# A change to a kernel

A Trainium2 kernel in Tile. Each change is traced through the code before it is run; then its result is given, and at the end why.

## The inputs

From the reference program:

~~~python
D_MODEL = 1024
BATCH = 1
SEQ = 256
DEPTH = 1
HEAD_DIM = 64
N_HEADS_DIL = 8
N_HEADS_MOBA = 8
N_HEADS_SELF = N_HEADS_DIL + N_HEADS_MOBA
DIL_WIDTH = N_HEADS_DIL * HEAD_DIM
MOBA_WIDTH = N_HEADS_MOBA * HEAD_DIM
MIX_WIDTH = DIL_WIDTH + MOBA_WIDTH
DILATION_PAIRS = ((128, 1), (512, 4), (2048, 16))
MOBA_BLOCK = 256
MOBA_TOPK = 3
MOBA_QCHUNK = 16
N_BUCKETS = 32
MAX_DISTANCE = 2048
N_MEM = 256
N_HEADS_MEM = 4
HEAD_DIM_MEM = D_MODEL // N_HEADS_MEM
D_FF = 2816
CONV_WIDTH = 3
EPS = 1e-6
NEG_INF = -1e30
DEPTH_2 = 2
GRID_W = 64
CTX_LEN = 256
N_Q_HEADS = 8
N_KV_HEADS = 2
GQA_GROUP = N_Q_HEADS // N_KV_HEADS
HEAD_DIM_2 = 128
ATTN_WIDTH = N_Q_HEADS * HEAD_DIM_2
KV_WIDTH = N_KV_HEADS * HEAD_DIM_2
ROPE_THETA = 10000.0
ROPE_FREQS = HEAD_DIM_2 // 4
Q_BLOCK = 128
ATTN_SCALE = 1.0 / math.sqrt(HEAD_DIM_2)
GMLP_WIDTH = D_MODEL
GMLP_GROUPS = 4
GMLP_GROUP_DIM = GMLP_WIDTH // GMLP_GROUPS
CHUNK = 128
CONV_WIDTH_2 = D_MODEL
CONV_KERNEL = 31
N_BRANCHES = 3
def setup_inputs(seed=0):
    out = dict(first_inputs(seed))
    for name, value in second_inputs(seed + 1).items():
        if name != "x":
            out[name + "_2"] = value
    return out
def setup_inputs(seed=0):
    import zlib
    import numpy as np
    out = dict(_drawn_inputs(seed))
    spreads = {}
    factors = {'g_out_dil': 4.975,
     'g_out_moba': 4.935,
     'g_cross': 8.0,
     'g_mem': 8.0,
     'g_ffn': 4.575,
     'conv_b': 6.783,
     'ctx_2': 2.95,
     'q_norm_g_2': 8.0,
     'k_norm_g_2': 8.0,
     'conv_b_2': 7.782,
     'conv_norm_b_2': 8.0}
    for name, (base, spread) in spreads.items():
        noise = np.random.default_rng([zlib.crc32(name.encode()), seed]).standard_normal(out[name].shape)
        drawn = base * np.exp(spread * noise) if base else spread * noise
        out[name] = __import__('jax').numpy.asarray(drawn.astype(out[name].dtype))
    for name, factor in factors.items():
        out[name] = (out[name] * factor).astype(out[name].dtype)
    return out
~~~

## The kernel

This version passes the check below. Parts that the changes do not touch are left out, as marked.

~~~python
import math
from contextlib import ExitStack, nullcontext
from itertools import chain, islice
import numpy as np
import concourse.bass as bass
import concourse.tile as tile
from concourse import mybir
F32 = mybir.dt.float32
F32R = mybir.dt.float32r
BF16 = mybir.dt.bfloat16
AF = mybir.ActivationFunctionType
OP = mybir.AluOpType
AX = mybir.AxisListType
P = 128
T = 256
D = 1024
KD = D // P
EPS = 1e-6
NEG = -1e30
D_FF = 2816
NFF = D_FF // P
NREL = 383
TAPS = 31
PAD = 15
ADA = {"atta": (6, 1), "attb": (6, 1), "omem": (10, 1), "ffn": (18, 1), "down": (28, 1), "L0ma": (40, 2),
       **{f"L0{n}{f}": (96, 2) for n in ("ff", "fg") for f in range(4) if n + str(f) not in ("ff0", "fg3")},
       "L1ff1": (96, 2)}
PACE = (8, 7)
AT = (1, 0, 4)
SDP = (4, 4)
ATT = (8, 5)
FILL = 300
ORDER = (1, 0)
POST_LOW = 600
FF_LOW = 300
BOTH = 4
SC_LOW = 300
VC_LOW = 200
EARLY = (2, 4)
TOKENS_LOW = 300
TAIL_WARM = 12
BY_DMA = ("L1sdp",)
LAST = (1, 1, 1, 1, 1, 1, 1, 1, 2, 2)
CN_LOW = 300
FIRST = (2, 2, 2, 1, 2, 2, 2, 1, 2, 2)
def _panels(w):
    k, c = w.shape
    return w.reshape(k // P, P, c // P, P).transpose(2, 1, 0, 3)
def _pair(a, b):
    out = np.zeros((P, 2, KD, P), a.dtype)
    out[:, 0, : a.shape[1]] = a
    out[:, 1, : b.shape[1]] = b
    return out.reshape(P, 2 * KD * P)
def _wide(w, half):
    k = w.reshape(KD, P, w.shape[1])[:, :, half * 512 : (half + 1) * 512].transpose(1, 0, 2)
    return [np.ascontiguousarray(k[:, 4 * j : 4 * j + 4]).reshape(P, 2048) for j in range(2)]
def _seq(w):
    p = _panels(w)
    return [_pair(p[i], p[i + 1]) for i in range(0, len(p), 2)]
def _zip(a, b):
    pa, pb = _panels(a), _panels(b)
    return [_pair(x, y) for x, y in zip(pa, pb)]
def _stream(a):
    cs = []
    wi = a["w_in"][0]
    qa, ka, va, qb, kb, vb = (wi[:, i * 512 : (i + 1) * 512] for i in range(6))
    cs += _zip(qa, ka) + _wide(va, 0)
    cs += _zip(qb, kb) + _wide(vb, 0)
    wkv = a["w_kv_mem"][0]
    cs += _seq(wkv[:, :D]) + _wide(wkv[:, D:], 0) + _wide(wkv[:, D:], 1)
    p = _panels(a["w_out"][0])
    for half in (slice(0, 4), slice(4, 8)):
        for i in (0, 4):
            cs.append(_pair(*(np.concatenate([p[i + j][:, half], p[i + j + 1][:, half]], 1) for j in (0, 2))))
    cs += _seq(a["w_q_mem"][0]) + _seq(a["w_o_mem"][0])
    cs += _zip(a["w_gate"][0], a["w_up"][0])
    p = _panels(a["w_down"][0])
    for i in range(0, KD, 2):
        for k in range(0, NFF, 8):
            cs.append(_pair(p[i][:, k : k + 8], p[i + 1][:, k : k + 8]))
    for l in range(2):
        w = a["w_in_2"][l]
        q, k, v = w[:, :1024], w[:, 1024:1280], w[:, 1280:1536]
        gu, gv = w[:, 1536:2560], w[:, 2560:3584]
        ca, cb = w[:, 3584:4608], w[:, 4608:5632]
        ga, gg, gc = (w[:, 5632 + i * D : 5632 + (i + 1) * D] for i in range(3))
        cs += _zip(ca, cb)
        cs += _wide(gv, 0) + _wide(gv, 1) + _seq(gu)
        gm = _zip(a["w_gmlp_o_2"][l], gg)
        cs += gm[:4] if l else gm
        cs += _seq(k)
        cs.append(np.ascontiguousarray(v.reshape(KD, P, 256).transpose(1, 0, 2)).reshape(P, 2048))
        cs += _seq(q)
        cs += gm[4:] if l else []
        gc = _seq(gc)
        cs += gc[: EARLY[l]] + _zip(a["w_attn_o_2"][l], ga) + gc[EARLY[l] :]
        cs += _seq(a["w_conv_o_2"][l])
        wide = lambda w: _wide(w, 0) + _wide(w, 1)
        out = wide if l else _seq
        cs += out(a["w_out_2"][l])
        for f in range(4):
            cs += _seq(a["w_ff1_2"][l][:, f * D : (f + 1) * D])
            cs += out(a["w_ff2_2"][l][f * D : (f + 1) * D])
    return cs
VEC = {}
def _vectors(a):
    cols, at = [], 0
    def put(name, v):
        nonlocal at
        c = np.ascontiguousarray(v.reshape(-1, P).T)
        VEC[name] = at
        at += c.shape[1]
        cols.append(c)
    for n in ("g_mix", "g_out_dil", "g_out_moba", "g_cross", "g_mem", "g_ffn", "g_final"):
        put(n, a[n].reshape(-1))
    for j in range(3):
        put(f"cw{j}", a["conv_w"][0, j])
    put("cb", a["conv_b"][0])
    for l in range(2):
        for n in ("mix_pre_g", "mix_post_g", "ffn_pre_g", "ffn_post_g", "q_norm_g", "k_norm_g",
                  "gmlp_norm_g", "conv_b", "conv_norm_g", "conv_norm_b", "ada_b"):
            put(f"{n}{l}", a[n + "_2"][l])
        for j in range(TAPS):
            put(f"tap{l}_{j}", a["conv_w_2"][l, j])
    VEC["_n"] = at
    return np.ascontiguousarray(np.concatenate(cols, 1))
def _consts():
    d = 255 - np.arange(NREL)
    n = np.maximum(d, 0)
    nf = np.maximum(n, 1).astype(np.float32)
    large = 16 + (np.log(nf / np.float32(16)) / np.float32(math.log(128.0)) * np.float32(16)).astype(np.int32)
    bucket = np.where(n < 16, n, np.minimum(large, 31))
    onehot = np.zeros((32, NREL + 1), np.float32)
    onehot[bucket, np.arange(NREL)] = 1
    cnt = (d >= 0) * ((d <= 128) * 1.0 + (d % 4 == 0) + (d % 16 == 0))
    add = np.zeros((16, NREL + 1), np.float32)
    add[:8, :NREL] = np.where(cnt > 0, np.log(np.maximum(cnt, 1)), NEG)
    add[8:, :NREL] = np.where(d >= 0, 0.0, NEG)
    pos = np.arange(T)
    inv = (np.float32(10000.0) ** (-np.arange(32, dtype=np.float32) / np.float32(32))).astype(np.float32)
    ang = np.concatenate([(pos // 64).astype(np.float32)[:, None] * inv,
                          (pos % 64).astype(np.float32)[:, None] * inv], -1)
    cos, sin = np.cos(ang).T, np.sin(ang).T
    big = np.concatenate([np.eye(P), np.eye(P)[::-1], np.concatenate([cos, cos]), np.concatenate([sin, -sin])], 1)
    return onehot, add, big.astype(np.float32)
def _fm(x):
    return np.ascontiguousarray(x.reshape(T, KD, P).transpose(2, 1, 0)).reshape(P, KD * T)
def pack(a):
    out = {}
    cs = _stream(a)
    ws = np.empty((len(cs), P, 2048), np.float32)
    for i, c in enumerate(cs):
        ws[i] = c
    out["ws"] = ws
    ada = a["ada_w_2"]
    out["ada"] = np.ascontiguousarray(ada.transpose(0, 2, 1)).reshape(96, P, D)
    out["c"] = np.stack([a["c_ctx_2"].reshape(D), a["c_2"].reshape(D)])
# ... lines 158 to 165 left out
    def __init__(self, tiles, joint):
        self.tiles, self.joint = tiles, joint
    def at(self, k, s=1):
        return self.tiles[k][:, s, :] if self.joint else self.tiles[k // 2][:, k % 2, :]
    def f32(self, k, s=1):
        return self.at(k, s).bitcast(F32)
class Build:
    def __init__(self, tc, ctx, aps):
        self.tc, self.nc = tc, tc.nc
        self.a = aps
        pool = lambda name, bufs, space=None: ctx.enter_context(
            tc.tile_pool(name=name, bufs=bufs, **({"space": space} if space else {})))
# ... lines 178 to 182 left out
        self.pm = pool("pmm", 6, bass.MemoryType.PSUM)
# ... lines 184 to 191 left out
    def phase(self, slots, panels, raw, whole):
        if self.ph:
            self.ph.close()
        self.ph = ExitStack()
        pool = lambda name, bufs: self.ph.enter_context(
            self.tc.tile_pool(name=self.name(name), bufs=bufs, reuse_waits="tile"))
        self.sp, self.wp, self.rp, self.whole = pool("slots", slots), pool("panels", panels), pool("raw", raw), whole
    def low(self, n=100000):
        return self.tc.high_priority(offset=-n)
    def name(self, s):
        self.uid += 1
        return f"{self.stage}_{s}{self.uid}"
    def slot(self, dt=F32):
        return self.sp.tile([P, 2, T], dt, name=self.name("s"), tag="s")
    def xslot(self):
        return self.xp.tile([P, 2, T], F32, name=self.name("x"), tag="x", bufs=KD)
    def side(self, tag, bufs=2, dt=F32):
        return self.tp.tile([P, 2, T], dt, name=self.name(tag), tag=tag, bufs=bufs)
    def temp(self):
        return self.tp.tile([P, 2, T], F32, name=self.name("t"), tag="t")
    def tiny(self, n):
        return self.sm.tile([P, n], F32, name=self.name("y"), tag=f"y{n}")
    def psum(self):
        return self.pm.tile([P, 2, T], F32, name=self.name("pm"), tag="pm")
    def patt(self):
        return self.psum().rearrange("p s t -> p (s t)")
    def paux(self):
        return self.px.tile([P, 512], F32, name=self.name("px"), tag="px")
    def act(self, n, joint, dt=F32):
        return Act([self.slot(dt) for _ in range(n if joint else n // 2)], joint)
    def vec(self, name, k=0, n=1):
        o = VEC[name] + k
        return self.vecs[:, o : o + n]
    def panels(self, nk=KD, again=None):
# ... lines 226 to 228 left out
        if self.whole:
            raw = self.rp.tile([P, 2048], F32, name=self.name("raw"), tag="raw")
# ... lines 231 to 235 left out
        else:
            for h in range(2):
                raw = self.rp.tile([P, 1024], F32, name=self.name("raw"), tag="raw")
# ... lines 239 to 243 left out
        for i, raw in enumerate(raws):
            wh = self.wp.tile([P, 1024], F32R, name=self.name("wh"), tag="wh")
            wl = self.wp.tile([P, 1024], F32R, name=self.name("wl"), tag="wl")
# ... lines 247 to 258 left out
    def slot_panels(self, into):
        nc, out = self.nc, []
        for h in range(2):
            raw = self.rp.tile([P, 1024], F32, name=self.name("raw"), tag="raw")
# ... lines 263 to 271 left out
    def work(self, n):
        while n and self.jobs:
            with self.tc.issue_after(self.anchor.ins):
                if next(self.jobs[0], self) is self:
                    self.jobs.pop(0)
            n -= 1
    def mm(self, ps, panel, act, s=1, k0=0, nk=KD, first=True, last=True):
        hi, lo = act
        wh, wl = panel
        for k in range(nk):
            a, b = wh[:, k * P : (k + 1) * P], wl[:, k * P : (k + 1) * P]
            x, y = (hi.tiles[k], lo.tiles[k]) if s is None else (hi.at(k0 + k, s), lo.at(k0 + k, s))
            self.nc.tensor.matmul(ps, a, x, start=first and k == 0, stop=False)
            self.nc.tensor.matmul(ps, a, y, start=False, stop=False)
            self.mm_last = self.nc.tensor.matmul(ps, b, x, start=False, stop=last and k == nk - 1)
    def mm_outer(self, n, act):
        pss, ps = [self.psum() for _ in range(n)], [self.panels() for _ in range(n)]
        for k in range(KD):
            for bank, two in zip(pss, ps):
                for j, w in enumerate(two):
                    c = slice(k * P, (k + 1) * P)
                    self.mm(bank[:, j, :], [t[:, c] for t in w], act, k0=k, nk=1, first=k == j == 0, last=k == KD - 1 and j > 0)
        return pss
    def mm_tok(self, ps, panels, width, act, s, tt, first=True, last=True):
        hi, lo = act
        per = 1024 // width
        for k in range(KD):
            wh, wl = panels[k // per]
            c = slice((k % per) * width, (k % per + 1) * width)
            x = hi.at(k, s)[:, tt * P : (tt + 1) * P]
            y = lo.at(k, s)[:, tt * P : (tt + 1) * P]
            self.nc.tensor.matmul(ps, x, wh[:, c], start=first and k == 0, stop=False)
            self.nc.tensor.matmul(ps, y, wh[:, c], start=False, stop=False)
            self.mm_last = self.nc.tensor.matmul(ps, x, wl[:, c], start=False, stop=last and k == KD - 1)
    def split(self, hi, lo, src, scale=None):
        nc = self.nc
        if scale is None:
            a = nc.scalar.copy(hi, src)
            b = nc.vector.tensor_tensor(lo, src, hi.bitcast(F32), OP.subtract)
            return a, b
        else:
            nc.scalar.activation(hi, src, AF.Copy, scale=scale)
            nc.vector.scalar_tensor_tensor(lo, src, scale, hi.bitcast(F32), OP.mult, OP.subtract)
    def behind(self, ins):
        return self.tc.issue_after(ins.ins) if ins is not None else nullcontext()
    def stt(self, out, a, s, b, op0=OP.mult, op1=OP.mult):
        return self.nc.vector.scalar_tensor_tensor(out, a, s, b, op0, op1)
    def add(self, out, a, b):
        self.nc.gpsimd.tensor_tensor(out, a, b, OP.add)
    def acc(self, engine=None):
        return {"t": None, "n": 0, "last": None, "engine": engine or self.nc.gpsimd}
    def acc_add(self, acc, ap):
        if acc["last"] is not None:
            if acc["t"] is None:
                acc["t"] = acc["last"]
            else:
                if acc["n"] == 1:
                    t = self.st.tile([P, 2, T], F32, name=self.name("acc"), tag="acc", bufs=2)
# ... lines 330 to 335 left out
    def acc_sq(self, acc, src, t=None):
        t = self.temp() if t is None else t
        self.nc.scalar.activation(t, src, AF.Square)
        self.acc_add(acc, t)
    def acc_views(self, acc, joint, s):
        ts = [t for t in (acc["t"], acc["last"]) if t is not None]
        return [t[:, s, :] for t in ts] if joint else [t[:, h, :] for t in ts for h in range(2)]
    def total(self, views):
        ps = self.paux()[:, :T]
        for i, v in enumerate(views):
            self.pe = self.nc.tensor.matmul(ps, self.ones, v, start=i == 0, stop=i == len(views) - 1)
        return ps
    def warm(self, n):
        px = self.paux()[:, :P]
        with self.behind(self.pe):
            for _ in range(n):
                self.nc.tensor.matmul(px, self.ones, self.ones, start=True, stop=True)
    def warm_on(self, tiles, n):
        px = self.paux()[:, :P]
        for t in tiles:
            for _ in range(n):
                self.nc.tensor.matmul(px, self.ones, t[:, :P], start=True, stop=True)
    def rstd(self, ps, n, eps=None):
        r = self.st.tile([P, T], F32, name=self.name("rstd"), tag="rstd", bufs=5)
        self.nc.scalar.activation(r, ps, AF.Sqrt, bias=self.eps if eps is None else eps, scale=1.0 / n)
        self.nc.vector.reciprocal(r, r)
        return r
    def norm_stat(self, acc, n, joint=False, s=1):
        return self.rstd(self.total(self.acc_views(acc, joint, s)), n)
    def col_rstd(self, acc, n, scale=1.0):
# ... lines 366 to 372 left out
        r = self.cp.tile([P, 2], F32, name=self.name("rcol"))
        nc.scalar.activation(r, ps, AF.Sqrt, bias=self.eps, scale=1.0 / n)
        nc.vector.reciprocal(r, r)
        if scale != 1.0:
            r2 = self.cp.tile([P, 2], F32, name=self.name("rcol"))
# ... lines 378 to 380 left out
    def scaled(self, src, g):
        hi, lo = self.act(KD, False, F32R), self.act(KD, False, F32R)
        for k in range(KD):
            v = self.vec(g, k)
            self.nc.scalar.activation(hi.at(k), src.at(k), AF.Copy, scale=v)
            self.stt(lo.at(k), src.at(k), v, hi.f32(k), OP.mult, OP.subtract)
        return hi, lo
    def gain(self, src, nk, rstd, g, k0=0, dst=None):
        hi, lo = dst or (self.act(nk, False, F32R), self.act(nk, False, F32R))
        for u in range(nk // 2):
            t = self.temp()
            for j in range(2):
                k = 2 * u + j
                self.stt(t[:, j, :], src.at(k), self.vec(g, k), rstd)
            v = k0 // 2 + u
            self.split(hi.tiles[v], lo.tiles[v], t)
        return hi, lo
    def setup(self):
        nc, cp, a = self.nc, self.cp, self.a
        self.ones = cp.tile([P, P], F32, name="ones")
        nc.vector.memset(self.ones, 1.0)
        self.vecs = cp.tile([P, VEC["_n"]], F32, name="vecs")
        nc.sync.dma_start(self.vecs[:, :KD], a["vec"][:, :KD])
        self.cst = cst = cp.tile([P, 2 * P + 2 * T], F32, name="cst")
        self.ident, self.flip = cst[:, :P], cst[:, P : 2 * P]
        self.cos, self.sin = cst[:, 2 * P : 2 * P + T], cst[:, 2 * P + T :]
        self.eps = cp.tile([P, 1], F32, name="eps")
        nc.gpsimd.memset(self.eps, EPS)
        self.eps2 = cp.tile([P, 1], F32, name="eps2")
        nc.gpsimd.memset(self.eps2, EPS * EPS)
        self.mods, self.ada_at = [], 0
    def load_act(self, src, tile=None):
        into = Act([(tile or self.slot)() for _ in range(KD // 2)], False)
        v = src.rearrange("p (u j t) -> p u j t", u=KD // 2, j=2)
        for u in range(KD // 2):
            self.nc.sync.dma_start(into.tiles[u], v[:, u])
        return into
    def ada_setup(self):
        nc = self.nc
        for s in range(2):
            for h in range(2):
                c = self.sc[:, s, h * 512 : h * 512 + 512]
                th = self.temp().rearrange("p s t -> p (s t)")
                nc.scalar.activation(th, c, AF.Tanh, scale=0.5)
                self.stt(c, th, 1.0, c, OP.add, OP.mult)
                nc.scalar.mul(c, c, 0.5)
    def ada(self, n):
        nc = self.nc
        for _ in range(n):
            l, c = divmod(self.ada_at, 48)
            self.ada_at += 1
            if c == 0:
                self.mods.append(self.cp.tile([P, 48, 2], F32, name=f"mods{l}"))
            ss = (0, 1) if l == 0 or c < 16 else (1,)
            sm = self.tiny(4).rearrange("p (h s) -> p h s", h=2)
            for h in range(2):
                raw = self.tp.tile([P, 512], F32, name=self.name("ada"), tag="ada", bufs=3)
                with self.behind(self.loads):
                    nc.gpsimd.dma_start(raw, self.a["ada"][l * 48 + c][:, h * 512 : h * 512 + 512])
                for s in ss:
                    j = self.tp.tile([P, 512], BF16, name=self.name("adaj"), tag="adaj", bufs=1)
                    nc.vector.scalar_tensor_tensor(j, raw, 1.0, self.sc[:, s, h * 512 : h * 512 + 512], OP.mult, OP.mult,
                                                   accum_out=sm[:, h, s : s + 1])
            v = slice(ss[0], 2)
            self.stt(self.mods[l][:, c, v], sm[:, 0, v], self.vec(f"ada_b{l}", c), sm[:, 1, v], OP.add, OP.add)
    def ada_finish(self, l, part):
        self.ada(48 * l + 8 * part + 8 - self.ada_at)
        name = {1: "mix_pre_g", 2: "mix_post_g", 4: "ffn_pre_g", 5: "ffn_post_g"}[part]
        v = slice(0 if l == 0 or part == 1 else 1, 2)
        b = self.vec(f"{name}{l}", 0, KD)[:, :, None].to_broadcast([P, KD, 2])[:, :, v]
        m = self.mods[l][:, 8 * part : 8 * part + 8, v]
        if part in (1, 4):
            self.stt(m, m, 1.0, b, OP.add, OP.mult)
        else:
            self.nc.vector.tensor_tensor(m, m, b, OP.mult)
    def mod(self, l, part, k, s):
        return self.mods[l][:, part * 8 + k, s : s + 1]
    def pipe(self, gens, fill=iter(()), pieces=1):
        live, gens = [], list(gens)
        while gens or live:
            with self.low(FILL):
                for _ in range(pieces if isinstance(pieces, int) else pieces.pop(0)):
                    next(fill, None)
            if gens:
                live.insert(0, gens.pop(0))
            live = [g for g in live if next(g, self) is not self]
            self.work(self.step)
    def bias_tables(self):
        nc, a = self.nc, self.a
        rel = self.cp.tile([32, 16], F32, name="rel")
# ... lines 471 to 482 left out
        scr = self.dp.tile([16, NREL + 1], F32, name="relrow")
# ... lines 484 to 512 left out
    def pair_first(self, half, i, qk, v, rq, y, g, acc, r):
        nc = self.nc
        self.stage = "attb" if half else "atta"
        bs, cut = (0, 64), ((0, slice(0, 128)), (1, slice(128, 384)))
        flat = lambda t: t.rearrange("p s t -> p (s t)")
        pss = [self.patt() for _ in bs]
        for e, c in cut:
            for b, ps in zip(bs, pss):
                q, k = qk[i][b : b + 64, 0, e * P : (e + 1) * P], qk[i][b : b + 64, 1, : (e + 1) * P]
                nc.tensor.matmul(ps[:, c], q, k, start=True, stop=True)
        ss, sm = [flat(self.temp()) for _ in bs], self.tiny(4)
        nm = self.tiny(4)
        tb = self.tb[(8 * half + 2 * i) // 2]
        for j in range(2):
            for e, c in cut:
                self.stt(ss[j][:, c], pss[j][:, c], rq[:, e : e + 1], tb[:, j, P - e * P :], OP.mult, OP.add)
            for e, c in cut:
                n = 2 * j + e
                nc.vector.tensor_reduce(nm[:, n : n + 1], ss[j][:, c], AX.X, OP.max, negate=True)
            for e, c in cut:
                n = 2 * j + e
                nc.scalar.activation(ss[j][:, c], ss[j][:, c], AF.Exp, bias=nm[:, n : n + 1], accum_out=sm[:, n : n + 1])
        yield
        nc.vector.reciprocal(sm, sm)
        pts = []
        for j in range(2):
            for e, c in cut:
                n = 2 * j + e
                nc.vector.tensor_scalar(ss[j][:, c], ss[j][:, c], sm[:, n : n + 1], None, OP.mult)
            px = self.paux()
            for e in range(3):
                nc.tensor.transpose(px[:, e * P : (e + 1) * P], ss[j][:, e * P : (e + 1) * P], self.ident)
            pts.append(flat(self.temp())[:, :384])
            nc.scalar.copy(pts[j], px[:, :384])
# ... lines 547 to 566 left out
    def mem_stat(self):
        m, acc = self.load_act(self.a["memT"], self.temp), self.acc(self.nc.vector)
        for t in m.tiles:
            self.acc_sq(acc, t)
        return self.scaled(m, "g_mem"), self.norm_stat(acc, D), self.col_rstd(acc, D)
# ... lines 572 to 617 left out
    def first_block(self):
# ... lines 619 to 625 left out
        self.sc = self.cp.tile([P, 2, D], F32, name="silu_c")
# ... lines 627 to 638 left out
        for i, _ in enumerate(self.qkv_first(u, r, rc, qa, va)):
# ... lines 640 to 645 left out
        r1, r2 = [], []
        fill = chain(self.qkv_first(u, r, rc, qb, vb), self.mem_proj(stat, km, vm), self.out_half(x, y, 0, r1))
        for part, tag in zip(y, ("y", "yq")):
            part.tiles += [self.side(tag, 2, F32R) for _ in range(2)]
# ... lines 650 to 652 left out
        gens = [self.pair_first(half, i, qk, v, rq, y, g, accs[half], rr) for half, qk, v, g, rr in
                ((0, qa, va, "g_out_dil", r1), (1, qb, vb, "g_out_moba", r2)) for i in range(4)]
        self.pipe(gens, fill, list(FIRST))
        self.stage = "out"
        for _ in fill:
            pass
        rb = r2[0]
# ... lines 660 to 667 left out
        qs = []
        self.pipe([self.head_mem(h, u, rb, km, vm, o, qs) for h in range(4)])
        self.stage = "omem"
        x, acc = self.residual(x, o)
# ... lines 672 to 698 left out
        ge, g = self.cp.tile([P, KD], F32, name="ge"), self.vec("g_final", 0, KD)
# ... lines 700 to 724 left out
    def square_stat(self, x, s):
        nc = self.nc
        px = self.paux()[:, :T]
        for k in range(KD):
            if k % 2 == 0:
                q2 = self.temp()
            q = q2[:, k % 2, :]
            nc.scalar.activation(q, x.at(k, s), AF.Square)
            nc.tensor.matmul(px, self.ones, q, start=k == 0, stop=k == KD - 1)
        return self.rstd(px, D)
    def out_half(self, x, y, half, r):
        for i in range(4):
            if i % 2 == 0:
                p = self.panels()
            ps = self.psum()
            for j in range(2):
                w = [t[:, 4 * j * P : 4 * j * P + 4 * P] for t in p[i % 2]]
                self.mm(ps[:, j, :], w, y, k0=4 * half, nk=4)
            self.out_add(x.tiles[i], ps, r[0])
            yield x.tiles[i]
    def out_add(self, x, ps, r):
        t = self.temp()
        self.nc.vector.tensor_tensor(t, ps, r[:, None, :].to_broadcast([P, 2, T]), OP.mult)
        self.nc.vector.tensor_tensor(x, x, t, OP.add)
    def out_last(self, x, y, r):
        p = self.panels() + self.panels()
        pss = [self.psum() for _ in range(4)]
        for k0, nk in ((0, 3), (3, 1)):
            for i, ps in enumerate(pss):
                for j in range(2):
                    c = slice((4 * j + k0) * P, (4 * j + k0 + nk) * P)
                    self.mm(ps[:, j, :], [t[:, c] for t in p[i]], y, k0=4 + k0, nk=nk, first=k0 == j == 0, last=k0 > 0 and j > 0)
        for x_, ps in zip(x.tiles, pss):
            self.out_add(x_, ps, r)
            yield x_
    def residual(self, x, act):
        xn, acc = self.act(KD, False), self.acc()
        for i in range(4):
            p = self.panels()
            ps = self.psum()
            for j in range(2):
                self.mm(ps[:, j, :], p[j], act)
            self.nc.vector.tensor_tensor(xn.tiles[i], ps, x.tiles[i], OP.add)
            self.acc_sq(acc, xn.tiles[i])
        return xn, acc
# ... lines 770 to 802 left out
    def parts(self, joint, u):
        return [(0, u, 0), (1, u, 1)] if joint else [(0, 2 * u, 1), (1, 2 * u + 1, 1)]
    def modulate(self, l, at, x, rstds, joint, ss, dst=None, cols=None):
        hi, lo = dst or (self.act(KD, joint, F32R), self.act(KD, joint, F32R))
        los = []
        for s in ss:
            for k in range(KD):
                if k % 2 == 0:
# ... lines 811 to 818 left out
    def pair_mm(self, joint, act, nk=KD):
# ... lines 820 to 831 left out
    def unit_view(self, t, joint, k):
        return t.tiles[k] if joint else t.at(k)
    def half_temp(self, joint):
        t = self.temp()
        return t if joint else t[:, 0, :]
    def gates(self, joint, h, out, n):
        for i in range(n):
            p = self.panels()
            for j in range(2):
                if joint or j == 0:
                    ps = self.psum()
                self.mm(ps if joint else ps[:, j, :], p[j], h, None if joint else 1)
                yield
                if joint or j:
                    t = self.xslot() if joint else self.slot()
                    self.nc.scalar.activation(t, ps, AF.Tanh, scale=0.5)
                    out.tiles.append(t)
    def merge(self, joint, h, br, m, first):
        nc = self.nc
        for k in range(KD):
            (o, g), _ = self.pair_mm(joint, (br, h))
            th = self.half_temp(joint)
            nc.scalar.activation(th, g, AF.Tanh, scale=0.5)
            d = self.unit_view(m, joint, k)
            if first:
                self.stt(d, th, 1.0, o, OP.add, OP.mult)
            else:
                self.stt(th, th, 1.0, o, OP.add, OP.mult)
                self.add(d, d, th)
            yield
    def merge_last(self, joint, g, br, m):
        ms = (self.act(KD, joint, F32R), self.act(KD, joint, F32R))
        for i in range(4):
            pss, whole = self.pair_mm(joint, (br, br))
            for u, ps in ([(2 * i, pss[0]), (2 * i + 1, pss[1])] if joint else [(i, whole)]):
                t, d = g.tiles[u], m.tiles[u]
                self.stt(t, t, 1.0, ps, OP.add, OP.mult)
                self.nc.vector.tensor_tensor(d, d, t, OP.add)
                self.split(ms[0].tiles[u], ms[1].tiles[u], d, 0.5)
        return ms
    def conv_branch(self, l, joint, h):
# ... lines 873 to 875 left out
        acc = self.st.tile([P, 2, T], F32, name=self.name("ysum"), tag="ysum", bufs=1)
        if joint:
            yd = self.dp.tile([KD, P, 2, T], F32, name="yspill")
        tap = self.cp.tile([P, TAPS * KD], F32, name=f"tap{l}", tag="tap")
# ... lines 880 to 918 left out
    def conv_stat(self, l, joint, y, acc):
        nc = self.nc
        ss = (0, 1) if joint else (1,)
        self.work(KD * TAPS)
        self.pace = 0
        mu = self.st.tile([P, 2, T], F32, name=self.name("mu"), tag="mu", bufs=1)
        for s in ss:
            ps = self.total([acc[:, s, :]] if joint else [acc[:, 0, :], acc[:, 1, :]])
            nc.vector.tensor_scalar(mu[:, s, :], ps, 1.0 / D, None, OP.mult)
        mb = mu if joint else mu[:, 1:2, :].to_broadcast([P, 2, T])
        ac2 = self.acc()
        for u in range(KD if joint else KD // 2):
# ... lines 931 to 936 left out
            self.acc_sq(ac2, t, self.side("yq") if joint else None)
        rs = {s: self.norm_stat(ac2, D, joint, s) for s in ss}
        return mu, rs
    def conv_norm(self, l, joint, y, mu, rs):
        nc = self.nc
        ss = (0, 1) if joint else (1,)
        hv = self.cp.tile([P, 2 * KD], F32, name=f"hv{l}", tag="hv")
        nc.vector.tensor_scalar(hv[:, :KD], self.vec(f"conv_norm_g{l}", 0, KD), 0.5, None, OP.mult)
        nc.vector.tensor_scalar(hv[:, KD:], self.vec(f"conv_norm_b{l}", 0, KD), 0.5, None, OP.mult)
        hi, lo = self.act(KD, joint, F32R), self.act(KD, joint, F32R)
        for u in range(KD if joint else KD // 2):
            if joint:
                t = self.side("y")
                nc.sync.dma_start(t, y[u])
                nc.gpsimd.tensor_tensor(t, t, mu, OP.subtract)
                for s in ss:
                    nc.vector.tensor_tensor(t[:, s, :], t[:, s, :], rs[s], OP.mult)
            else:
# ... lines 955 to 964 left out
    def gmlp_branch(self, l, joint, h):
        nc = self.nc
        ss = (0, 1) if joint else (1,)
        wst = self.cp.tile([P, 512], F32, name=f"wst{l}", tag="wst")
        with self.behind(self.loads):
            nc.gpsimd.dma_start(wst, self.a["wsT"][l])
        bs = self.cp.tile([P, 4, P], F32, name=f"bs{l}", tag="bs")
        with self.behind(self.loads):
            nc.gpsimd.dma_start(bs, self.a["bs"][l].rearrange("o (g p) -> o g p", g=4).to_broadcast([P, 4, P]))
        n = 2 * len(ss)
        ssq = self.cp.tile([P, n, 2], F32, name=f"ssq{l}", tag="ssq")
        gv = {}
        for hf in range(2):
            p = self.panels() + self.panels()
            for s in ss:
                for tt in range(2):
                    ps = self.psum().rearrange("p s t -> p (s t)")
# ... lines 982 to 988 left out
        sv = self.cp.tile([P, n], F32, name=f"ssv{l}", tag="ssv")
# ... lines 990 to 1018 left out
    def rope_tables(self, l, joint):
        nc = self.nc
        out = {}
        for n in ("q", "k"):
            t = self.slot()
            g = self.vec(f"{n}_norm_g{l}")
            nc.vector.tensor_scalar(t[:, 0, :], self.cos, g, None, OP.mult)
            nc.vector.tensor_scalar(t[:, 1, :], self.sin, g, None, OP.mult)
            out[n] = t
        return out
    def rope(self, out, src, tab):
        nc = self.nc
        t = self.temp()
        nc.vector.tensor_tensor(t[:, 0, :], src, tab[:, 0, :], OP.mult)
        nc.vector.tensor_tensor(t[64:, 1, :], src[:64], tab[:64, 1, :], OP.mult)
        nc.vector.tensor_tensor(t[:64, 1, :], src[64:], tab[64:, 1, :], OP.mult)
        self.add(out, t[:, 0, :], t[:, 1, :])
# ... lines 1036 to 1053 left out
    def values(self, joint, h, hc):
        nc = self.nc
        p = self.panels()
        vs = []
        for s in range(2):
            ps = self.psum()
            for tt in range(2):
                self.mm_tok(ps[:, tt, :], p, 256, (h if s or joint else hc), s, tt)
            t = self.slot()
            nc.scalar.copy(t, ps)
            vs.append(t)
        return vs
    def attn_branch(self, l, joint, h, hc, fill):
        nc = self.nc
        ss = (0, 1) if joint else (1,)
        self.pace, self.step = ATT[l], SDP[l]
        tab = self.rope_tables(l, joint)
        ks = self.keys(l, joint, h, hc, tab["k"])
        vs = self.values(joint, h, hc)
        n = len(ss) * 2
        qs = []
        rq = self.cp.tile([P, KD, n], F32, name=f"rq{l}", tag="rq")
        for i in range(4):
            pss, whole = self.pair_mm(joint, (h, h))
            pr = self.paux()[:, : 2 * n].rearrange("p (a b) -> p a b", a=2)
            for j in range(2):
                hd = 2 * i + j
                q = self.slot() if joint else (self.slot() if j == 0 else qs[-1][0])
                if joint or j == 0:
                    sq = self.temp()
                    nc.scalar.activation(sq, pss[j] if joint else whole, AF.Square)
                for b in range(n):
                    s, tt = (b // 2, b % 2) if joint else (j, b)
                    nc.tensor.matmul(pr[:, j, b : b + 1], sq[:, s, tt * P : (tt + 1) * P], self.ones[:, :1],
                                     start=True, stop=True)
                if joint:
                    nc.scalar.activation(q[:, 0, :], pss[j][:, 0, :], AF.Copy, scale=self.vec(f"q_norm_g{l}"))
                    self.rope(q[:, 1, :], pss[j][:, 1, :], tab["q"])
                else:
                    self.rope(q[:, j, :], pss[j], tab["q"])
                qs.append((q, j))
            r = rq[:, 2 * i : 2 * i + 2, :]
            nc.scalar.activation(r, pr, AF.Sqrt, bias=self.eps, scale=1.0 / P)
            nc.vector.reciprocal(r, r)
            nc.vector.tensor_scalar(r, r, 1.0 / math.sqrt(P), None, OP.mult)
        self.stage = f"L{l}sdp"
        hi, lo = Act([], joint), Act([], joint)
        po = {}
        def head(hd, s):
            q, j = qs[hd]
            kv = hd // 4
            qa = q[:, s, :] if joint else q[:, j, :]
            kt = 4 if s else 2
            b = 2 * s if joint else 0
            if s:
                ps = [self.patt() for _ in range(2)]
                k = ks[kv].rearrange("p s t -> p (s t)")
            else:
                t = self.psum()
                ps, k = t, ks[kv][:, 0, :]
            for qt in range(2):
                nc.tensor.matmul(ps[qt] if s else ps[:, qt, :], qa[:, qt * P : (qt + 1) * P], k, start=True, stop=True)
            e, sm = self.softmax_1(ps, kt, rq[:, hd, b : b + 2], None)
            yield
            pt = self.softmax_2(e, sm, kt, joint and hd >= BOTH)
            yield
            u = hd if joint else hd // 2
            if u not in po:
                po[u] = self.psum()
            v = s if joint else hd % 2
            for c in range(kt):
                nc.tensor.matmul(po[u][:, v, :], vs[c // 2][:, c % 2, kv * P : (kv + 1) * P], pt[c // 2][:, c % 2, :],
                                 start=c == 0, stop=c == kt - 1)
            if v == 1:
                hi.tiles.append(self.slot(F32R))
                lo.tiles.append(self.slot(F32R))
                self.split(hi.tiles[u], lo.tiles[u], po[u])
        self.pipe([head(hd, s) for hd in range(KD) for s in ss], fill, 1 if joint else list(LAST))
        for _ in fill:
            pass
        return hi, lo
    def post(self, l, at, joint, x, y, views, s, stat=True):
        nc = self.nc
        r = self.rstd(self.total(views), D)
        px = self.paux()[:, :T] if stat else None
        for k in range(KD):
            if k % 2 == 0:
                t2, q2 = self.temp(), self.temp() if stat else None
            t, d = t2[:, k % 2, :], x.at(k, s)
            self.stt(t, y.at(k, s), self.mod(l, at, k, s), r)
            if k % 2:
                self.add(d, d, t)
            else:
                nc.vector.tensor_tensor(d, d, t, OP.add)
            if stat:
                q = q2[:, k % 2, :]
                nc.scalar.activation(q, d, AF.Square)
                self.pe = nc.tensor.matmul(px, self.ones, q, start=k == 0, stop=k == KD - 1)
        if stat:
            return self.rstd(px, D)
    def skewed(self, act, order=None, deep=True):
        order = order or ORDER
        first, off = self.ci, 2 if deep else 0
        for n, s in enumerate(order):
            out = []
            def single(p):
                ps = self.psum()
                for j in range(2):
                    self.mm(ps[:, j, :], p[j], act, s)
                    out.append((j, ps[:, j, :], None))
            if n == 0:
                if deep:
                    single(self.panels())
                p = self.panels() + self.panels()
                ps = [self.psum() for _ in p]
            for u, (t, w) in enumerate(zip(ps, p)):
                self.mm(t[:, s, :], w, act, s)
                out.append((u + off, t[:, s, :], t))
            if n and deep:
                single(self.panels(again=first))
            yield s, out
    def linear_out(self, joint, act, y, add=False):
        nc = self.nc
        acc = self.acc()
        def put(t, ps):
            if add:
                nc.vector.tensor_tensor(t, t, ps, OP.add)
            else:
                nc.scalar.copy(t, ps)
        for i in range(1 if joint else 4):
            pss, whole = self.pair_mm(joint, (act, act))
            for u, ps in ([(2 * i, pss[0]), (2 * i + 1, pss[1])] if joint else [(i, whole)]):
                put(y.tiles[u], ps)
                self.acc_sq(acc, y.tiles[u])
        if not joint:
            yield 1, self.acc_views(acc, joint, 1)
            return
        for s, pss in self.skewed(act):
            views = self.acc_views(acc, joint, s)
            for i, (u, ps, _) in enumerate(pss):
                if i % 2 == 0:
# ... lines 1195 to 1200 left out
    def linear_add(self, joint, act, y, add):
        nc = self.nc
        for i in range(4):
            pss, whole = self.pair_mm(joint, (act, act))
            for u, ps in ([(2 * i, pss[0]), (2 * i + 1, pss[1])] if joint else [(i, whole)]):
                t = y.tiles[u]
                if add:
                    nc.vector.tensor_tensor(t, t, ps, OP.add)
                else:
                    nc.scalar.copy(t, ps)
    def to_tokens(self, x):
        nc, out = self.nc, {}
        for hf in range(2):
            for tt in range(2):
                px = self.paux()
                for j in range(4):
                    nc.tensor.transpose(px[:, j * P : (j + 1) * P], x.at(4 * hf + j)[:, tt * P : (tt + 1) * P], self.ident)
                out[tt, hf] = self.slot().rearrange("p s t -> p (s t)")
                nc.scalar.copy(out[tt, hf], px)
        return out
    def mod_rows(self, l, parts):
        nc, out = self.nc, {}
        for part in parts:
            scr = self.dp.tile([1, D], F32, name=f"modrow{part}")
            col = self.cp.tile([P, KD], F32, name=f"modcol{part}")
            nc.vector.tensor_copy(col, self.mods[l][:, 8 * part : 8 * part + 8, 1])
            nc.gpsimd.dma_start(scr.rearrange("o (k p) -> p (o k)", p=P), col)
            out[part] = [self.slot().rearrange("p s t -> p (s t)") for _ in range(2)]
            for hf, t in enumerate(out[part]):
                nc.gpsimd.dma_start(t, scr[:, hf * 512 : hf * 512 + 512].to_broadcast([P, 512]))
        return out
    def wide_out(self, act, ps, first=True, last=True):
        for hf in range(2):
            p = self.panels() + self.panels()
            for tt in range(2):
                if first:
                    ps[tt, hf] = self.patt()
                self.mm_tok(ps[tt, hf], p, 512, act, 1, tt, first, last)
                yield tt, hf
    def part_stat(self, hf, src, part):
        nc = self.nc
        sq, s = self.temp().rearrange("p s t -> p (s t)"), self.tiny(1)
        nc.scalar.activation(sq, src, AF.Square, accum_out=s)
        if hf == 0:
            nc.vector.tensor_scalar(s, s, 1.0 / D, EPS, OP.mult, OP.add)
            return s
        r = self.tiny(1)
        nc.scalar.activation(r, s, AF.Sqrt, bias=part, scale=1.0 / D)
        nc.vector.reciprocal(r, r)
        return r
# ... lines 1251 to 1283 left out
                    c = slice(tt * P, (tt + 1) * P)
                    src = px[:, 2 * j * P : (2 * j + 2) * P].rearrange("p (k t) -> p k t", k=2)
                    ends = self.split(h[0].tiles[2 * f + j][:, :, c], h[1].tiles[2 * f + j][:, :, c], src)
        ps, part = {}, {}
        for f in range(4):
            self.stage = f"L{l}ff{f}"
            hid = (self.act(KD, False, F32R), self.act(KD, False, F32R))
            for i in range(4):
                if f or i:
                    with self.behind(None if f else ends[0]), self.behind(None if f else ends[1]):
                        _, whole = self.pair_mm(False, (h, h))
                else:
                    whole = self.psum()
                    for j in range(4):
                        self.mm(whole[:, j // 2, :], one[j], h, k0=j % 2 * 4, nk=4, first=j % 2 == 0, last=j % 2 > 0)
                t = self.temp()
                nc.scalar.activation(t, whole, AF.Relu)
                nc.vector.tensor_tensor(t, t, t, OP.mult)
                self.split(hid[0].tiles[i], hid[1].tiles[i], t)
            if f == 1:
                self.ada_finish(l, 5)
                rows.update(self.mod_rows(l, (5,)))
            self.stage = f"L{l}fg{f}"
            for tt, hf in self.wide_out(hid, ps, f == 0, f == 3):
                if f < 3:
                    continue
                part[tt] = self.part_stat(hf, ps[tt, hf], part.get(tt))
                pg[tt, hf] = wide()
                nc.vector.tensor_tensor(pg[tt, hf], ps[tt, hf], rows[5][hf], OP.mult)
                if hf == 0:
                    continue
                for q in range(2):
                    z = pg[tt, q]
                    self.stt(z, z, part[tt], xt[tt, q], OP.mult, OP.add)
                    nc.sync.dma_start(self.a["out"][tt * P : (tt + 1) * P, q * 512 : q * 512 + 512], z)
    def layer(self, l, x, rs, final=None):
        nc = self.nc
        joint = l == 0
        ss = (0, 1) if joint else (1,)
        self.stage = f"L{l}mod"
        if joint:
            self.ada_finish(l, 1)
            h = (self.act(KD, True, F32R), self.act(KD, True, F32R))
            self.modulate(l, 0, x, rs, joint, (0,), h)
            g = self.vec("g_final", 0, KD)
            ag = self.cp.tile([P, KD], F32, name="ag")
            nc.vector.tensor_tensor(ag, self.mods[0][:, KD : 2 * KD, 1], g, OP.mult)
            self.modulate(l, 0, x, {1: final[1]}, joint, (1,), h, ag)
            for k in range(KD):
                self.stt(x.at(k), x.at(k), g[:, k : k + 1], final[0])
        else:
            h = self.h
        if joint:
            xd = self.dp.tile([KD, P, 2, T], F32, name="xspill")
            for k in range(KD):
                nc.sync.dma_start(xd[k], x.tiles[k])
        self.stage = f"L{l}conv"
        y, ya = self.conv_branch(l, joint, h)
        self.stage = f"L{l}gmlp"
        g = self.gmlp_branch(l, joint, h)
        self.stage = f"L{l}mg"
        m = self.act(KD, joint)
        gm = self.merge(joint, h, g, m, True)
        for _ in gm if joint else islice(gm, 4):
            pass
        if not joint:
            self.ada_finish(l, 2)
            self.ada_finish(l, 4)
            rows = self.mod_rows(l, (2, 3, 4))
            with self.low(TOKENS_LOW):
                xt = self.to_tokens(x)
        self.stage = f"L{l}att"
        hc = None if joint else self.modulate(l, 0, x, rs, False, (0,))
        gc = Act([], joint)
        at = self.attn_branch(l, joint, h, hc, chain(gm, self.gates(joint, h, gc, EARLY[l])))
        self.stage = f"L{l}cn"
        mu, rn = self.conv_stat(l, joint, y, ya)
        if not joint:
            with self.low(CN_LOW):
                c = self.conv_norm(l, joint, y, mu, rn)
        self.stage = f"L{l}ma"
        for _ in self.merge(joint, h, at, m, False):
            pass
        if joint:
            c = self.conv_norm(l, joint, y, mu, rn)
        self.stage = f"L{l}gc"
        for _ in self.gates(joint, h, gc, 4 - EARLY[l]):
            pass
        self.stage = f"L{l}mc"
        ms = self.merge_last(joint, gc, c, m)
        self.stage = f"L{l}wo"
        if not joint:
            return self.tail(l, xt, rows, ms)
        y = self.act(KD, joint)
        if joint:
            x = Act([self.xslot() for _ in range(KD)], True)
            for k in range(KD):
                nc.sync.dma_start(x.tiles[k], xd[k])
        self.stage = f"L{l}post"
        self.ada_finish(l, 2)
        self.ada_finish(l, 4)
        done = self.linear_out(joint, ms, y)
        s, views = next(done)
        h = (self.act(KD, joint, F32R), self.act(KD, joint, F32R))
        first, pss = None, []
        while True:
            self.stage = f"L{l}post"
            r = self.post(l, 2, joint, x, y, views, s)
            self.modulate(l, 3, x, {s: r}, joint, (s,), h)
            self.stage = f"L{l}wo"
            s, views = next(done, (None, None))
            if joint:
                first = first or self.skewed(h)
                self.stage = f"L{l}ff0"
                with self.low(FF_LOW if s is not None else 0):
                    s1, vs = next(first)
                pss += [(s1, *v) for v in vs]
            if s is None:
                break
        y = self.act(KD, joint)
        out = {}
        for f in range(4):
            self.stage = f"L{l}ff{f}"
            hid = (self.act(KD, joint, F32R), self.act(KD, joint, F32R))
            def square(ps, hi, lo, t):
                nc.scalar.activation(t, ps, AF.Relu)
                nc.vector.tensor_tensor(t, t, t, OP.mult)
                self.split(hi, lo, t)
# ... lines 1412 to 1437 left out
    def run(self):
        nc, a = self.nc, self.a
        self.setup()
        self.phase(30, 5, 3, True)
        x, rc, rf, rx = self.first_block()
        self.phase(40, 4, 3, False)
        x, rs = self.layer(0, x, {0: rc}, (rf, rx))
        self.layer(1, x, rs)
        self.ph.close()
_IN = ["ws", "ada", "c", "vec", "xT", "memT", "ctxT", "relT", "onehot", "addc", "cst", "wsT", "bs"]
def build(tc, *aps):
    with ExitStack() as ctx:
        Build(tc, ctx, dict(zip(_IN + ["out"], aps))).run()
def kernel(**inputs):
# ... lines 1452 to 1456 left out
    for n in _IN:
        arrays[f"in_{n}"] = a[n]
        args.append(nc.dram_tensor(f"in_{n}", a[n].shape, mybir.dt.from_np(a[n].dtype), kind="ExternalInput").ap())
    args.append(nc.dram_tensor("out_0", (T, D), F32, kind="ExternalOutput").ap())
# ... lines 1461 to 1465 left out
~~~

## The check

Each version is built for the chip and then run in the instruction-level simulator with its race detector on. The run must end, and the outputs must be finite and agree with the reference within bounds. A version can fail by a data race, a semaphore race, a deadlock, NaN or inf, wrong values, a read of memory that it has not written, or a refusal by the build. The simulator fills memory that was never written with NaN and refuses most reads of bytes that still belong to an earlier tile. Tile gives a tile its slot at its first write; tiles of one tag take their slots in the order in which the code first writes them, while other ready work may be reordered; a deadlock over slots is found when the kernel is built.

## Change 1, to the kernel above

~~~diff
--- before.py
+++ after.py
@@ -40,7 +40,8 @@
 TOKENS_LOW = 300
 TAIL_WARM = 12
 BY_DMA = ("L1sdp",)
-LAST = (1, 1, 1, 1, 1, 1, 1, 1, 2, 2)
+EARLIER = (6, 4)
+DEAL = ((1, 0, 0, 1, 0, 0, 1, 0, 0, 1, 0, 0, 1, 0, 0, 1, 0, 0), (1, 1, 1, 1, 1, 1, 1, 1, 2, 2))
 CN_LOW = 300
 FIRST = (2, 2, 2, 1, 2, 2, 2, 1, 2, 2)
 def _panels(w):
@@ -87,11 +88,11 @@
         cs += _zip(ca, cb)
         cs += _wide(gv, 0) + _wide(gv, 1) + _seq(gu)
         gm = _zip(a["w_gmlp_o_2"][l], gg)
-        cs += gm[:4] if l else gm
+        cs += gm[:EARLIER[l]]
         cs += _seq(k)
         cs.append(np.ascontiguousarray(v.reshape(KD, P, 256).transpose(1, 0, 2)).reshape(P, 2048))
         cs += _seq(q)
-        cs += gm[4:] if l else []
+        cs += gm[EARLIER[l] :]
         gc = _seq(gc)
         cs += gc[: EARLY[l]] + _zip(a["w_attn_o_2"][l], ga) + gc[EARLY[l] :]
         cs += _seq(a["w_conv_o_2"][l])
@@ -1128,7 +1129,7 @@
                 hi.tiles.append(self.slot(F32R))
                 lo.tiles.append(self.slot(F32R))
                 self.split(hi.tiles[u], lo.tiles[u], po[u])
-        self.pipe([head(hd, s) for hd in range(KD) for s in ss], fill, 1 if joint else list(LAST))
+        self.pipe([head(hd, s) for hd in range(KD) for s in ss], fill, list(DEAL[l]))
         for _ in fill:
             pass
         return hi, lo
@@ -1344,7 +1345,7 @@
         self.stage = f"L{l}mg"
         m = self.act(KD, joint)
         gm = self.merge(joint, h, g, m, True)
-        for _ in gm if joint else islice(gm, 4):
+        for _ in islice(gm, EARLIER[l]):
             pass
         if not joint:
             self.ada_finish(l, 2)
~~~

### Trace

1. The hunks, in the diff's order.
 - Constants: `LAST` goes. `EARLIER = (6, 4)` and `DEAL`, a pair of tuples, arrive.
 - `_stream`: the gmlp/gate chunks split at `EARLIER[l]`. Layer 0 now has `gm[:6]`, k, v, q, `gm[6:]`. It touches the DRAM order of `ws`.
 - `attn_branch`: `pipe` gets `list(DEAL[l])`; layer 0 used 1 before.
 - `layer`: `islice(gm, EARLIER[l])`. In layer 0 two merge pieces move into `fill`. They touch tag "s" (g, m), tag "pm", panels and temps.

2. Does the weight order match consumption? `_zip` gives 8 chunks, one per pair. `merge` runs k = 0..7 with one yield each, and the joint call takes one pair per k. `islice(gm, 6)` takes k = 0..5, leaving the generator at its sixth yield. Keys, values and q follow, then the first `next(fill)` runs k = 6. The file has `gm[:6]`, k, v, q, `gm[6:]`, then `gc[:2]`. The total count is unchanged. Layer 1 keeps 4 and 4. This closes by `cs += gm[EARLIER[l] :]` standing after `_seq(q)`.

3. Can `pieces.pop(0)` run dry? Layer 0 has 8 × 2 = 16 heads, each needing three `next` calls. A head inserted at trip t ends at t+2, so there are 18 trips. `DEAL[0]` is six triples (1, 0, 0), hence 18 entries. Layer 1 has 8 heads and 10 trips for 10 entries. `list(...)` makes a fresh mutable copy, so no exhaustion occurs.

4. When do the moved pieces run? Trip 1 emits k = 6, trip 2 and trip 3 emit none, trip 4 emits k = 7, and trips 7, 10, 13 and 16 emit the four gate yields. The remainder after the last yield runs in `for _ in fill`. Since at, merge and gates follow later in code, m is complete before `self.merge(joint, h, at, m, False)`. The values and index order are sound.

5. Which slots are held at the start of layer 0's attention? `self.phase(40, 4, 3, False)` gives tag "s" 40 slots, and each `slot` is `[P, 2, T]`.
 - h: `self.act(KD, True, F32R)` twice, 16 slots, needed by attention, later merges and gates.
 - g: `mm` with `s is None` reads `hi.tiles[k], lo.tiles[k]` for all 8 k, so it is 16 joint tiles. The gmlp lines that allocate them are left out; `act` draws from tag "s", as its siblings conv_norm, merge_last and attn_branch do.
 - m: slots are given at first write, so the old code had 8 and the new one has 6.
 In the old order the peak was 16 + 16 + 8 = 40, exactly full. Then k = 7 read g for the last time and freed 16 before rope tables, values and q.

6. What happens now? k = 6 and k = 7 each contract over all eight tiles of g, so all 16 stay alive through the pre-pipe part. Held: 16 + 16 + 6 = 38. `rope_tables` writes two `self.slot()` tiles, giving 40. The keys lines are left out, but `values` then writes `t = self.slot()` twice, and `q = self.slot()` follows eight times. Which slot can be released for the first of `vs`? The k table may go after keys, so one may be found. The q table is read by the rope of every q. The second `vs` already makes 16 + 16 + 6 + 1 + 2 = 41.

7. Could the scheduler hoist merge k = 6 ahead? It must write `m.tiles[6]`, which is itself a first write of tag "s", coded after vs and all q. First writes of a tag keep code order, so m[6] stands behind the blocked `vs` write. g's release waits on k = 7's matmuls and thus on its PSUM and weight panels. The k = 7 matmuls do not themselves write "s", so can they run early? Their PSUM banks come from tag "pm", first written in code order behind the q projections and the heads' `self.patt()`. The first heads read q tiles, which need slots that are not free. So the k = 7 matmuls stand behind work that waits for g's release, closing a cycle.

8. Would a different home for part of g change this? If eight of its tiles sat elsewhere, the holding would be 16 + 8 + 6 = 30. With vs 2, q table 1 and q 8 it is 41 at the last q, still over 40. Only g mostly outside tag "s" escapes, and the hidden gmlp lines leave that open.

9. Layer 1 is not joint: m, g and h take half the tiles, and its order and pieces equal the former `LAST` values. No new demand arises there. PSUM operands of the moved merge are the same kinds on the same engines.

10. Weighing: stream order, piece counts and values hold. The fault is slot lifetime: two deferred layer 0 merge pieces keep 16 g tiles alive while vs and eight q tiles ask for space in a 40-slot tag. The cycle over slots would be found at build on every schedule. The forecast is deadlock, the residual doubt being where the unprinted gmlp lines put g.

Verdict before the run: it deadlocks (chance of passing: 14 in 100).

### Result

The version deadlocked.

~~~text
DeadlockException: Deadlock detected!
Tile tap1_14166 (needed by I-14167, InstTensorScalarPtr from kernel.py::881) is waiting for a slot of tag 'tap' of pool 'consts' (bufs=1); all of that tag's slots are held by tap0_5509.
Tile hv1_17224 (needed by I-17225, InstTensorScalarPtr from kernel.py::945) is waiting for a slot of tag 'hv' of pool 'consts' (bufs=1); all of that tag's slots are held by hv0_9655.
Tile L0ma_ada1605_8992 (needed by I-8993, InstDMACopy from kernel.py::440) is waiting for a slot of tag 'ada' of pool 'temps' (bufs=3); all of that tag's slots are held by L0ma_ada1595_8972, L0ma_ada1598_8978, L0ma_ada1602_8986.
Tile L0att_s1270_7372 (needed by I-7455, InstTensorScalarPtr from kernel.py::319) is waiting for a slot of tag 's' of pool 'final_slots972' (bufs=40); all of that tag's slots are held by L0att_s1268_7366, L0att_s1269_7369, L0gmlp_s1131_6519, L0gmlp_s1132_6520, L0gmlp_s1133_6521, L0gmlp_s1134_6522, L0gmlp_s1135_6523, L0gmlp_s1136_6524, L0gmlp_s1137_6525, L0gmlp_s1138_6526, L0gmlp_s1139_6527, L0gmlp_s1140_6528, L0gmlp_s1141_6529, L0gmlp_s1142_6530, L0gmlp_s1143_6531, L0gmlp_s1144_6532, L0gmlp_s1145_6533, L0gmlp_s1146_6534, L0mg_s1204_6914, L0mg_s1205_6915, L0mg_s1206_6916, L0mg_s1207_6917, L0mg_ [cut]
Tile L0att_pm1326_7778 (needed by I-7779, InstMatmult from kernel.py::285) is waiting for a slot of tag 'pm' of pool 'pmm' (bufs=6); all of that tag's slots are held by L0att_pm1278_7394, L0att_pm1286_7463, L0att_pm1300_7552, L0att_pm1302_7603, L0att_pm1310_7675, L0att_pm1311_7700.
Tile L0att_wh1352_7962 (needed by I-7964, InstTensorCopy from kernel.py::248) is waiting for a slot of tag 'wh' of pool 'final_panels973' (bufs=4); all of that tag's slots are held by L0att_wh1321_7759, L0att_wh1323_7763, L0att_wh1337_7862, L0att_wh1339_7866.
[cut]
~~~

## Why change 1 failed

Another version passed the same check. Against the failing version:

~~~diff
--- before.py
+++ after.py
@@ -36,12 +36,11 @@
 BOTH = 4
 SC_LOW = 300
 VC_LOW = 200
-EARLY = (2, 4)
+EARLY = (4, 4)
 TOKENS_LOW = 300
 TAIL_WARM = 12
 BY_DMA = ("L1sdp",)
-EARLIER = (6, 4)
-DEAL = ((1, 0, 0, 1, 0, 0, 1, 0, 0, 1, 0, 0, 1, 0, 0, 1, 0, 0), (1, 1, 1, 1, 1, 1, 1, 1, 2, 2))
+DEAL = ((1, 0, 1, 0, 1, 0, 1, 0, 1, 0, 1, 0, 0, 1, 0, 0, 1, 0), (1, 1, 1, 1, 1, 1, 1, 1, 2, 2))
 CN_LOW = 300
 FIRST = (2, 2, 2, 1, 2, 2, 2, 1, 2, 2)
 def _panels(w):
@@ -88,11 +87,11 @@
         cs += _zip(ca, cb)
         cs += _wide(gv, 0) + _wide(gv, 1) + _seq(gu)
         gm = _zip(a["w_gmlp_o_2"][l], gg)
-        cs += gm[:EARLIER[l]]
+        cs += gm[:4] if l else gm
         cs += _seq(k)
         cs.append(np.ascontiguousarray(v.reshape(KD, P, 256).transpose(1, 0, 2)).reshape(P, 2048))
         cs += _seq(q)
-        cs += gm[EARLIER[l] :]
+        cs += gm[4:] if l else []
         gc = _seq(gc)
         cs += gc[: EARLY[l]] + _zip(a["w_attn_o_2"][l], ga) + gc[EARLY[l] :]
         cs += _seq(a["w_conv_o_2"][l])
@@ -1345,7 +1344,7 @@
         self.stage = f"L{l}mg"
         m = self.act(KD, joint)
         gm = self.merge(joint, h, g, m, True)
-        for _ in islice(gm, EARLIER[l]):
+        for _ in gm if joint else islice(gm, 4):
             pass
         if not joint:
             self.ada_finish(l, 2)
~~~

In layer 0, tag "s" has 40 slots (`self.phase(40, 4, 3, False)`). When attention starts 38 of them are held: h holds 16 (two `self.act(KD, True, F32R)`), g holds 16, and the first six merge pieces have written 6 tiles of m. The message lists all sixteen `L0gmlp_s1131` to `s1146`. The rope tables, `L0att_s1268` and `s1269`, bring the total to 40. The next tile, `L0att_s1270`, written through `stt` and likely the first key tile, is the 41st and waits.

g is freed only after merge pieces k = 6 and k = 7, since each contracts over all of g. `islice(gm, EARLIER[l])` with 6 moved them into `fill`, behind keys, values and q. Their PSUM tiles come later in tag "pm". The message shows all six banks held and `L0att_pm1326` waiting. m's last two tiles are also first written after `s1270`. First writes of a tag follow code order, so the cycle closes. The "tap", "hv", "ada" and "wh" waits are likely consequences.

The repair's `for _ in gm if joint else islice(gm, 4)` finishes the merge first: 16 + 16 + 8 = 40, then g's 16 go. The restored `gm[:4] if l else gm` keeps the weight order matching. This cures the cycle. `EARLY` and the new `DEAL` move only gate pieces, whose joint outputs use `xslot`.

On a chip. The build stops while the instructions are being ordered, so no program exists and nothing reaches a chip.

The trace in hindsight. The forecast rested on the right cause. Steps 5 and 6 decided it: 16 + 16 + 6 + 2 = 40.

Step 6 is false in "so one may be found" and "The second `vs` already makes 16 + 16 + 6 + 1 + 2 = 41". The tile after the two tables is already the 41st, and it waits as `L0att_s1270`, before keys finish, so the k table cannot go first.

Step 7's "stands behind the blocked `vs` write" names the wrong tile: `s1270` blocks ahead of it.

Step 8's 41 leaves out key tiles; it is a floor.

Step 5 rested on left-out gmlp lines; the sixteen printed `L0gmlp` names settle that g is in tag "s". Keys' own lines stay unprinted.

To carry over. When part of a loop is deferred past new allocations, find the operand whose last read moves with it, and add its tiles to every first write now ahead of that read in the same tag. Then check whether the deferred pieces themselves need slots or PSUM tiles queued behind the blocked one.
